# A change to a kernel

A Trainium2 kernel in raw Bass. Each change is traced through the code before it is run; then its result is given, and at the end why.

## The inputs

From the reference program:

~~~python
D_MODEL = 1024
BATCH = 1
SEQ = 512
DEPTH = 2
MIX_WIDTH = D_MODEL
MLA_WIDTH = D_MODEL // 2
SGU_WIDTH = D_MODEL // 4
POOL_WIDTH = D_MODEL // 4
MLA_HEADS = 4
V_HEAD = MLA_WIDTH // MLA_HEADS
QK_NOPE = 64
QK_ROPE = 32
QK_HEAD = QK_NOPE + QK_ROPE
Q_LORA = D_MODEL // 4
KV_LORA = D_MODEL // 8
ROPE_THETA = 10000.0
Q_BLOCK = 128
SGU_HEADS = 4
SGU_HEAD_DIM = SGU_WIDTH // SGU_HEADS
CHUNK = 128
POOL_WINDOWS = (2, 4, 8, 16)
POOL_GROUPS = len(POOL_WINDOWS)
POOL_GROUP_DIM = POOL_WIDTH // POOL_GROUPS
IN_WIDTH = Q_LORA + KV_LORA + QK_ROPE + 2 * SGU_WIDTH + POOL_WIDTH
FFN_HIDDEN = -(-8 * D_MODEL // (3 * 256)) * 256
EPS = 1e-6
HG_HEADS = 4
HG_HEAD_DIM = 128
HG_DIM = HG_HEADS * HG_HEAD_DIM
GLA_HEADS = 4
GLA_DK = 64
GLA_DV = 128
GLA_KDIM = GLA_HEADS * GLA_DK
GLA_VDIM = GLA_HEADS * GLA_DV
GLA_RANK = 16
GLA_TAU = 16.0
LA_CHUNK = 64
NSA_HEADS = 8
NSA_KV_GROUPS = 2
NSA_REP = NSA_HEADS // NSA_KV_GROUPS
NSA_DH = 64
NSA_DIM = NSA_HEADS * NSA_DH
SLC_BLK = 64
def setup_inputs(seed=0):
    out = dict(first_inputs(seed))
    for name, value in second_inputs(seed + 1).items():
        if name != "x":
            out[name + "_2"] = value
    return out
def setup_inputs(seed=0):
    import zlib
    import numpy as np
    out = dict(_drawn_inputs(seed))
    spreads = {}
    factors = {'g_mix_norm': 3.57,
     'g_q_lat': 8.0,
     'g_kv_lat': 4.229,
     'g_q_head': 7.56,
     'g_k_head': 8.0,
     'g_sgu_v': 26.944,
     'b_spatial': 8.0,
     'g_out_mla': 6.026,
     'g_out_sgu': 8.0,
     'g_out_pool': 8.0,
     'g_ffn_norm': 6.457,
     'norm1_g_2': 4.216,
     'hg_lb_2': 8.0,
     'hg_norm_g_2': 44.994,
     'gla_b_2': 4.319,
     'gla_norm_g_2': 43.733,
     'cmp_pos_k_2': 157.688,
     'cmp_pos_v_2': 123.098,
     'cmp_w1_k_2': 10.016,
     'cmp_w2_k_2': 9.751,
     'norm2_g_2': 19.251,
     'final_norm_g_2': 25.788,
     'cmp_w1_v_2': 2.724}
    for name, (base, spread) in spreads.items():
        noise = np.random.default_rng([zlib.crc32(name.encode()), seed]).standard_normal(out[name].shape)
        drawn = base * np.exp(spread * noise) if base else spread * noise
        out[name] = __import__('jax').numpy.asarray(drawn.astype(out[name].dtype))
    for name, factor in factors.items():
        out[name] = (out[name] * factor).astype(out[name].dtype)
    return out
~~~

## The kernel

This version passes the check below. Parts that the changes do not touch are left out, as marked.

~~~python
import math
from contextlib import ExitStack
import numpy as np
import concourse.bass as bass
from concourse import mybir
F32 = mybir.dt.float32
F32R = mybir.dt.float32r
I32 = mybir.dt.int32
U32 = mybir.dt.uint32
ACT = mybir.ActivationFunctionType
ALU = mybir.AluOpType
AX_X = mybir.AxisListType.X
P = 128
T = 512
NT = T // P
D = 1024
ND = D // P
LAYERS = 2
EPS = 1e-6
NEG = -1e30
TILE = 1024
RING = 3
# ... lines 23 to 25 left out
FFN_TILES = 3 * FB
PER1 = MIX1_TILES + FFN_TILES
PER2 = MIX2_TILES + FFN_TILES
BASE2 = LAYERS * PER1
# ... lines 30 to 33 left out
def columns(spec):
    out, at = {}, 0
# ... lines 36 to 39 left out
CONST, NCONST = columns([
# ... lines 41 to 45 left out
PAR1, NPAR1 = columns([
# ... lines 47 to 51 left out
NPAR = max(NPAR1, NPAR2)
class Signal:
    def __init__(self, sem, per, start=0):
        self.sem, self.per, self.start = sem, per, start
    def __call__(self, n, k):
        return self.sem, n * self.per + (self.start + k)
def build(nc, xT, pos, wstream, params, const, outT):
    ctx = ExitStack()
    with ctx:
        def sb(name, shape, dt=F32):
            return ctx.enter_context(nc.sbuf_tensor(name, shape, dt))
        def signal(name, per, start=0):
            return Signal(ctx.enter_context(nc.semaphore(name)), per, start)
        def later(first, per):
            return Signal(first.sem, per, first.start + LAYERS * first.per)
        x = sb("x", [P, ND, T])
        ring = sb("ring", [P, RING, TILE])
        cst = sb("cst", [P, NCONST])
        par = sb("par", [P, NPAR])
# ... lines 71 to 73 left out
        lbt = sb("lbt", [P, 40])
# ... lines 75 to 90 left out
        bank = [ctx.enter_context(nc.psum_tensor(f"bank{i}", [P, T], F32)) for i in range(8)]
# ... lines 92 to 101 left out
        def C(name, rows=slice(0, P)):
            return cst[rows, CONST[name]]
# ... lines 104 to 117 left out
        m1 = {name: view(at, *dims) for name, at, dims in [
# ... lines 119 to 126 left out
        mix = h
        m2 = {}
        at = 0
# ... lines 130 to 150 left out
        ksl = rope2
# ... lines 152 to 158 left out
        early = [(act_hi[:, 8 + 4 * s:10 + 4 * s, :].rearrange("p a t -> p (a t)"),
# ... lines 160 to 168 left out
        usq = view(13312, ND, T)
        def weights1(s):
            return early[s] if s < 2 else (w_hi[:, s % 2, :], w_lo[:, s % 2, :])
# ... lines 172 to 180 left out
        BEFORE = 29
        BY_SCALAR = BEFORE
        EARLY = 6
        OWN = ZS + EARLY - BY_SCALAR
        MERGE = [("gate", n) for n in range(EARLY, 12)] + [("branch", n) for n in range(6)] + \
# ... lines 186 to 188 left out
        NMERGE = len(MERGE)
        GATE_TILE = (39, 42, 45, 46, 47, 48)
        HIDDEN_TILE = (40, 41, 43, 44)
        slot = [ctx.enter_context(nc.semaphore(f"weights_in_slot{r}")) for r in range(RING)]
        s_const = ctx.enter_context(nc.semaphore("constants_loaded"))
        s_x0 = [ctx.enter_context(nc.semaphore(f"x_loaded{i}")) for i in range(ND // 2)]
        s_pos = ctx.enter_context(nc.semaphore("positions_and_columns_loaded"))
        s_one = ctx.enter_context(nc.semaphore("one_laid"))
        s_par = signal("params_loaded", 16)
# ... lines 198 to 200 left out
        x_ready = signal("residual_block_ready", ND)
        n_sq = signal("norm_squares", ND)
# ... lines 203 to 210 left out
        u_ready = signal("mixer_input_block_ready", ND)
# ... lines 212 to 218 left out
        gate_s = signal("gate_scaled", FB, 3)
        act_v = signal("ffn_hidden_value", FB)
        act_w = signal("ffn_hidden_scaled", FB)
        act_h = signal("ffn_hidden_high", FB)
        h_h = signal("ffn_input_high", ND)
# ... lines 224 to 235 stand in the diff
        wo_h = signal("w_out_input_high", ND)
        wo_r = signal("w_out_input_ready", ND)
        z_mm = signal("projection_product", 19)
        z_out = signal("projection_copied", 19)
        z_sq = signal("z1_squares", 4)
# ... lines 241 to 308 left out
        lb_s = ctx.enter_context(nc.semaphore("lower_bounds"))
        lb_e = ctx.enter_context(nc.semaphore("lower_bound_exps"))
# ... lines 311 to 381 left out
        def halves(a, m, which):
            return a.rearrange("p (g two m) -> p g two m", two=2, m=m)[:, :, which, :]
# ... lines 384 to 437 left out
        FREE2 = [(w2_split, k + 1) for k in range(BY_SCALAR)] + [(w2_l, 2 * k + 2) for k in range(ZS - BY_SCALAR)]
        for t in range(39, 49):
            FREE2.append((ch_mm, HIDDEN_TILE.index(t) + 1) if t in HIDDEN_TILE else
                         (w2_l, 2 * (ZS - BY_SCALAR + GATE_TILE.index(t)) + 2))
        FREE2 += [(w2_split, BY_SCALAR + i + 1) for i in range(NMERGE + ND)]
        assert len(FREE1) == MIX1_TILES and len(FREE2) == MIX2_TILES, (len(FREE1), len(FREE2))
        @block.sync
        def _(sp):
            def load(t, r):
                sp.dma_start(ring[:, r, :],
                             wstream[bass.ds(t, 1)].rearrange("a p n -> p (a n)")).then_inc(slot[r], 16)
            def params_in(n):
                sp.dma_start(par[:, :], params[bass.ds(n, 1)].rearrange("a p n -> p (a n)")).then_inc(s_par.sem, 16)
            def layer(l, nf, base, per, free):
                mix = len(free)
                def wait_product(t):
                    if t < 0:
                        sp.wait_ge(*w_split(nf, t + 1))
                    elif t < mix:
                        if free[t] == "pad":
                            sp.wait_ge(*tile_in(l, base, per, t))
                        else:
                            sem, k = free[t]
# ... lines 461 to 467 stand in the diff
                params_in(nf + 1)
                with sp.Fori(1, 11) as it:
# ... lines 470 to 485 stand in the diff
                    .then_inc(s_out, 16)
            sp.wait_ge(s_out, 16 * (ND // 2))
        @block.tensor
        def _(pe):
            def product(out, lhsT, rhs, start=True, stop=True):
                return pe.matmul(out, lhsT, rhs, start=start, stop=stop)
            ALL = slice(0, P)
            def token_sums(b, parts):
                for m in range(NT):
                    for i, (a, rows) in enumerate(parts):
                        last = product(b[:, m:m + 1], a[rows, m * P:m * P + P], C("ones", rows)[:, 0:1],
                                       i == 0, i == len(parts) - 1)
                return last
            def spread(b, r, rows=P):
                for m in range(NT):
                    last = product(b[0:rows, m * P:m * P + P], r[:, m:m + 1].broadcast_to([P, rows]), C("ident"))
                return last
            def norm_sum(n, parts):
                token_sums(bank[6], [(usq[:, j, :], ALL) for j in parts]).then_inc(n_ss.sem, 1)
# ... lines 505 to 507 left out
            def spread_heads(b, r, first, n):
# ... lines 509 to 520 left out
            def token_tile(pair_, blocks, cols, outs, coming=None):
                for n, k in enumerate(blocks):
                    if coming is not None:
                        pe.wait_ge(*u_ready(coming, max(k + 1, NT)))
# ... lines 525 to 546 left out
            def ffn(nf, norm_pass, nsq):
                def gate_up(g, r, it):
                    for w, (banks, used) in enumerate(((bank[0:3], gate_s), (bank[3:6], act_ready))):
                        pe.wait_ge(w_split.sem, nf * FFN_TILES + it * 6 + (w_split.start + 2 * g + w + 1))
                        pe.wait_ge(used.sem, nf * FB + it * RING + (used.start + g - 2))
                        first = w == 0 and g == 0
                        if first:
                            pe.wait_ge(*x_ready(norm_pass, 6))
# ... lines 555 to 560 left out
                        if first:
                            pe.wait_ge(*n_ac(norm_pass, ND - 2))
                            pe.wait_ge(*n_sq(norm_pass, ND))
# ... lines 564 to 573 left out
                def down(d, it, first=False):
                    pe.wait_ge(w_split.sem, nf * FFN_TILES + it * 6 + (w_split.start + 2 * FB + d + 1))
# ... lines 576 to 587 left out
                down(0, 0, first=True)
                with pe.Fori(0, 3) as it:
# ... lines 590 to 597 left out
                pe.wait_ge(*w_split(nf, FFN_TILES - 1))
# ... lines 599 to 604 left out
                pe.wait_ge(*w_split(nf, FFN_TILES))
                for j in range(4, ND):
                    tail(FB - 2, j)
                    tail(FB - 1, j)
            def mixer1(l):
                def z_wait(g):
# ... lines 611 to 619 stand in the diff
                    last.then_inc(z_mm.sem, 1)
                def values(part):
                    pe.wait_ge(*w1_split(l, 5 + part))
                    if part == 0:
                        pe.wait_ge(*z_out(l, 3))
                    outs = [bank[1 + m // 2][:, (m % 2) * 256:(m % 2) * 256 + 256] for m in range(NT)]
                    token_tile(weights1(4 + part), range(4 * part, 4 * part + 4), 256, outs).then_inc(z_mm.sem, 1)
                def lat_sum(i):
                    blocks = ((0, 1), (2,))[i]
                    pe.wait_ge(*z_sq(l, blocks[-1] + 1))
                    token_sums(bank[3 + i], [(m1["sqlat"][:, c, :], ALL) for c in blocks]).then_inc(lat_ss.sem, 1)
# ... lines 631 to 633 left out
                def head_sum(i):
                    pe.wait_ge(*hd_sq(l, (3, 5)[i]))
                    parts = ((0, 0), (1, 1), (2, 2)) if i == 0 else ((3, 0), (4, 1))
                    for m in range(NT):
                        for n, (c, ind) in enumerate(parts):
                            last = product(bank[6][:, 4 * m:4 * m + 4], m1["hsq"][:, c, m * P:m * P + P],
                                           C("ind")[:, 4 * ind:4 * ind + 4], n == 0, n == len(parts) - 1)
                    last.then_inc(hd_ss.sem, 1)
                def rotate(i):
                    pe.wait_ge(*hd_n(l, 3 * i + 3))
                    product(bank[(5, 3)[i]][:, :], C("rot1"), (qx, kx)[i][:, 2, :]).then_inc(hd_rot.sem, 1)
# ... lines 645 to 650 stand in the diff
                lat_sum(0)
                dense(3, 3)
                norm_spread(2 * l)
                lat_sum(1)
                pe.wait_ge(*z_sq(l, 4))
                token_sums(bank[5], [(m1["sqkr"], slice(0, 32))]).then_inc(kr_ss.sem, 1)
# ... lines 657 to 660 left out
                pe.wait_ge(*tile_in(l, 0, PER1, 6))
                pe.wait_ge(*lat_n(l, 2))
                for i in range(3):
                    z_wait(6 + i)
                    for c in range(2):
                        at = c * 384 + i * P
                        last = product(bank[(6 + i) % 3][:, :], ring[:, 6 % RING, at:at + P], m1["qlat"][:, c, :],
                                       c == 0, c == 1)
                    last.then_inc(z_mm.sem, 1)
                pe.wait_ge(*tile_in(l, 0, PER1, 7))
# ... lines 671 to 675 left out
                def value(m):
                    g = (11, 12, 14, 15)[m]
                    z_wait(g)
                    product(bank[g % 3][:, :], m1["kvlat"][:, m * P:m * P + P],
                            ring[:, 7 % RING, 256:768]).then_inc(z_mm.sem, 1)
# ... lines 681 to 702 left out
                def score_pair(w):
                    for t in range(NT):
                        step = NT * w + t
                        if step >= 2:
                            pe.wait_ge(*at_m(l, step - 1))
# ... lines 708 to 801 left out
            def mixer2(l):
# ... lines 803 to 1023 left out
                def pair_pv(w, blocks):
# ... lines 1025 to 1032 left out
                    at = 128 * win + 64 * (j // 2)
# ... lines 1034 to 1051 left out
                def merge_gate(i, n, blocks=range(ND)):
                    if 0 in blocks:
                        pe.wait_ge(*w2_split(l, BY_SCALAR + i + 1))
# ... lines 1055 to 1065 left out
                def merge_branches(i, n):
                    pe.wait_ge(*w2_split(l, BY_SCALAR + i + 1))
# ... lines 1068 to 1106 left out
                for i, (kind, n) in enumerate(MERGE):
                    if kind == "branch":
                        merge_branches(i, n)
                    elif i > 1:
                        merge_gate(i, n)
                pe.wait_ge(*mg_s(l, 24))
                w_out(l + LAYERS, l, lambda l, k: w2_split(l, BY_SCALAR + NMERGE + k), m_hi, m_lo, range(ND))
# ... lines 1114 to 1121 left out
                for st in range(NT):
                    last = product(pv_bank(head)[:, st * P:T], lin_value(head, st), ST[head % 2][:, st, st * P:T],
                                   st == 0, st == NT - 1)
                last.then_inc(ln_pv.sem, 1)
            def lin_sum(l, head):
# ... lines 1127 to 1140 stand in the diff
            norm_spread(8)
        @block.gpsimd
        def _(po):
            def times_one(out, a, n):
                return po.tensor_tensor(out, a, one.broadcast_to([P, n]), ALU.mult)
            def halves(raw, pair_, high, count, done):
                times_one(pair_[0], raw, TILE).then_inc(high.sem, 1)
                po.wait_ge(high.sem, count)
                po.tensor_tensor(pair_[1], raw, pair_[0].bitcast(F32), ALU.subtract).then_inc(done.sem, 1)
            def mixer1(l):
                for s in range(10 + ND):
                    t = s if s < 6 else s + 2
                    po.wait_ge(*tile_in(l, 0, PER1, t))
                    if s == 2:
                        po.wait_ge(*down_out(l, 0))
                    elif 4 <= s < 8:
                        po.wait_ge(*z_mm(l, s - 1))
                    elif s in (8, 9):
                        po.wait_ge(*z_mm(l, (14, 17)[s - 8]))
                    elif s in (10, 11):
# ... lines 1161 to 1167 stand in the diff
                    po.wait_ge(sem, v + it * (16 * 6 // RING))
                    if s == 2:
                        po.wait_ge(*down_out(l + LAYERS, 0))
                    elif 4 <= s < 17:
                        po.wait_ge(*y_mm(l, s - 1))
                    elif s >= 17:
                        po.wait_ge(y_mm.sem, l * y_mm.per + it * 6 + (y_mm.start + s + 1))
                    halves(ring[:, s % RING, :], weights2(s), w2_h, l * w2_h.per + it * 6 + (w2_h.start + s + 1), w2_split)
                def split_merge(i):
                    t = MERGE_TILE + i
                    po.wait_ge(*tile_in(l, BASE2, PER2, t))
                    if i < NMERGE + 2:
                        po.wait_ge(*merge_freed(l, i))
                    else:
                        po.wait_ge(*wo_mm(l + LAYERS, i - NMERGE - 1))
                    n = BY_SCALAR + i + 1
                    halves(ring[:, t % RING, :], (w_hi[:, i % 2, :], w_lo[:, i % 2, :]), w2_h,
                           l * w2_h.per + (w2_h.start + n), w2_split)
                for s in range(17):
                    split(s)
                with po.Fori(0, 2) as it:
# ... lines 1189 to 1192 left out
            def ffn(l, nf, base, mix, per):
                def split(s, it=0):
                    raw, w = ring[:, (mix + s) % RING, :], s % 2
                    sem, v = tile_in(l, base, per, mix + s)
                    po.wait_ge(sem, v + it * 32)
                    if s < 2:
                        po.wait_ge(*wo_mm(nf, ND - 1 + s))
                    elif s < 2 * FB + 2:
                        po.wait_ge(gu_mm.sem, nf * gu_mm.per + it * 6 + (s - 1))
                    else:
                        po.wait_ge(down_mm.sem, nf * down_mm.per + it * 6 + (s - 2 * FB - 1))
                    if s < FFN_TILES - 1:
                        halves(raw, (w_hi[:, w, :], w_lo[:, w, :]), w_h, nf * w_h.per + it * 6 + (s + 1), w_split)
                    else:
                        for n, done in enumerate((w_first, w_split)):
                            c = slice(n * TILE // 2, (n + 1) * TILE // 2)
                            times_one(w_hi[:, w, c], raw[:, c], TILE // 2).then_inc(w_h.sem, 1)
                            po.wait_ge(*w_h(nf, FFN_TILES + n))
                            po.tensor_tensor(w_lo[:, w, c], raw[:, c], w_hi[:, w, c].bitcast(F32), ALU.subtract)\
                                .then_inc(done.sem, 1)
                for s in range(2):
                    split(s)
                with po.Fori(0, 7) as it:
                    for s in range(2, 8):
                        split(s, it)
                for s in range(44, 46):
                    split(s)
                with po.Fori(0, 3) as it:
                    for s in range(46, 52):
                        split(s, it)
                for s in range(64, 66):
                    split(s)
            po.sem_inc(w_split.sem, w_split.start)
            po.memset(one[:, :], 1.0).then_inc(s_one, 1)
            po.wait_ge(s_one, 1)
            with po.Fori(0, LAYERS) as l:
                mixer1(l)
                ffn(l, l, 0, MIX1_TILES, PER1)
            with po.Fori(0, LAYERS) as l:
                mixer2(l)
                ffn(l, l + LAYERS, BASE2, MIX2_TILES, PER2)
        @block.scalar
        def _(sc):
            def eps(rows, name="eps"):
                return C(name, rows)
# ... lines 1238 to 1249 stand in the diff
                for j in range(ND):
                    sc.activation(usq[:, j, :], x[:, j, :], ACT.Square).then_inc(n_sq.sem, 1)
            def norm_std(n):
                sc.wait_ge(*n_ss(n, 1))
                std(std4, bank[6], 1.0 / D, n_sd)
            def ffn(n, nf, gains, nsq):
                for j in range(ND):
                    sc.wait_ge(*x_ready(n, j + 1))
                    sc.activation(h_hi[:, j, :], x[:, j, :], ACT.Copy, scale=gains[:, j:j + 1]).then_inc(h_h.sem, 1)
                    sc.activation(nsq[:, j, :], x[:, j, :], ACT.Square).then_inc(n_sq.sem, 1)
                sc.wait_ge(*n_ss(n, 1))
                std(std4, bank[7], 1.0 / D, n_sd)
                sc.wait_ge(*n_rs(n, 1))
                sc.activation(rstd[:, 0, :], bank[6][:, :], ACT.Copy).then_inc(n_rp.sem, 1)
                def gate(g, r, it):
                    sc.wait_ge(gate_s.sem, nf * FB + it * 3 + (gate_s.start + g + 1))
                    sc.activation(sil[:, r, :], sil[:, r, :], ACT.Silu).then_inc(silu.sem, 1)
                with sc.Fori(0, 7) as it:
                    for r in range(3):
                        gate(r, r, it)
                gate(FB - 1, 0, 0)
            def mixer1(l):
# ... lines 1272 to 1274 left out
                def copy_z(g, dst, square=None, rows=ALL, done=None):
                    sc.wait_ge(*z_mm(l, g + 1))
                    if square is not None:
                        sc.activation(square, bank[g % 3][rows, :], ACT.Square).then_inc(done.sem, 1)
# ... lines 1279 to 1328 left out
                def pair_out(w):
                    sc.wait_ge(*at_v(l, w + 1))
                    for e in range(2):
                        c = 2 * w + e
                        sc.activation(mixsq[:, c, :], bank[2 + e][:, :], ACT.Square).then_inc(mx_sq.sem, 1)
# ... lines 1334 to 1341 left out
                for b in range(2):
                    col = par[:, PAR1["pool_scale"]][:, b:b + 1]
                    sc.wait_ge(*pl_mm(l, b + 1))
                    sc.activation(mixsq[:, 6 + b, :], bank[6 + b][:, :], ACT.Square, scale=col).then_inc(pl_q.sem, 1)
                    sc.activation(mix[:, 6 + b, :], bank[6 + b][:, :], ACT.Copy, scale=col).then_inc(pl_o.sem, 1)
# ... lines 1347 to 1361 left out
            def mixer2(l):
# ... lines 1363 to 1489 left out
                def cmp_exp(p):
                    sc.wait_ge(*cs_d(l, p + 1))
                    sc.activation(cm[p % 2], cm[p % 2], ACT.Exp).then_inc(cs_e.sem, 1)
# ... lines 1493 to 1569 left out
                for n in range(EARLY + 1, 24):
                    gate_out(n)
                    if n == 17:
                        for j in range(4):
                            merged_high(j)
                    elif n == 20:
                        for j in (4, 5):
# ... lines 1577 to 1598 stand in the diff
            def mul(out, a, b):
                return ve.tensor_tensor(out, a, b, ALU.mult)
            def add(out, a, b):
                return ve.tensor_tensor(out, a, b, ALU.add)
            def inverse(done, out=rstd4, a=std4):
                ve.reciprocal(out, a).then_inc(done.sem, 1)
            def front(j):
                ve.wait_ge(*u_h(j[0], j[1] + 1))
                ve.tensor_tensor(u_lo[j[1]], bank[j[1]][:, :], u_hi[j[1]].bitcast(F32), ALU.subtract)\
                    .then_inc(u_ready.sem, 1)
            def squares_added(n, squares, total, j):
                ve.wait_ge(*n_sq(n, j + 1))
                if j > 1:
                    ve.wait_ge(*n_ac(n, j - 1))
                add(total[:, :] if j < ND - 2 else squares[:, 0, :], squares[:, 0, :] if j == 1 else total[:, :],
                    squares[:, j, :]).then_inc(n_ac.sem, 1)
            def w_out(n, nf, gains, nsq, joined=None):
                def low(j):
                    ve.wait_ge(*h_h(nf, j + 1))
                    ve.scalar_tensor_tensor(h_lo[:, j, :], x[:, j, :], gains[:, j:j + 1], h_hi[:, j, :].bitcast(F32),
                                            ALU.mult, ALU.subtract).then_inc(f_ready.sem, 1)
                    if 0 < j < ND - 1:
                        squares_added(n, nsq, bank[6], j)
                for j in range(ND):
                    if joined is not None:
                        joined(j)
                    else:
                        ve.wait_ge(*wo_mm(nf, j + 1))
                        add(x[:, j, :], x[:, j, :], out_bank(j)[:, :]).then_inc(x_ready.sem, 1)
# ... lines 1628 to 1634 stand in the diff
                    ve.wait_ge(*n_rp(nf, 1))
                    ve.wait_ge(gu_mm.sem, nf * gu_mm.per + it * 6 + (2 * g + 1))
                    ve.wait_ge(act_ready.sem, nf * FB + it * RING + (act_ready.start + g - 2))
                    mul(sil[:, r, :], bank[r][:, :], rstd[:, 0, :]).then_inc(gate_s.sem, 1)
                    ve.wait_ge(silu.sem, nf * FB + it * RING + (g + 1))
                    ve.wait_ge(gu_mm.sem, nf * gu_mm.per + it * 6 + (2 * g + 2))
                    if isinstance(it, int):
                        hi, lo = act_hi[:, g, :], act_lo[:, g, :]
                    else:
                        hi, lo = (a[:, bass.ds(it * 3 + g, 1), :].rearrange("p a t -> p (a t)")
                                  for a in (act_hi, act_lo))
                    mul(sil[:, r, :], sil[:, r, :], bank[3 + r][:, :]).then_inc(act_v.sem, 1)
                    ve.wait_ge(act_v.sem, nf * FB + it * 3 + (g + 1))
                    mul(sil[:, r, :], sil[:, r, :], bank[6][:, :]).then_inc(act_w.sem, 1)
                    ve.wait_ge(act_w.sem, nf * FB + it * 3 + (g + 1))
                    ve.tensor_scalar(hi, sil[:, r, :], 1.0, None, ALU.mult).then_inc(act_h.sem, 1)
                    ve.wait_ge(act_h.sem, nf * FB + it * 3 + (g + 1))
                    ve.tensor_tensor(lo, sil[:, r, :], hi.bitcast(F32), ALU.subtract).then_inc(act_ready.sem, 1)
                with ve.Fori(0, 7) as it:
                    for r in range(3):
                        hidden(r, r, it)
                hidden(FB - 1, 0, 0)
# ... lines 1657 to 1672 stand in the diff
                for hd in range(4):
                    w = par[:, PAR1["w_sp"]][:, hd * P:hd * P + P]
                    mul(w, w, C("causalT")).then_inc(sg_w.sem, 1)
                ve.wait_ge(*n_sd(2 * l, 1))
                ve.scalar_tensor_tensor(e4, std4, EPS, std4, ALU.mult, ALU.mult).then_inc(n_e.sem, 1)
# ... lines 1678 to 1681 left out
                def variance(out, ss, scale, done):
                    ve.scalar_tensor_tensor(out, ss, scale, e4, ALU.mult, ALU.add).then_inc(done.sem, 1)
# ... lines 1684 to 1704 left out
                def step(i):
                    steps[0] += 1
                    i.then_inc(pw.sem, 1)
                    ve.wait_ge(*pw(l, steps[0]))
# ... lines 1709 to 1735 left out
                def rope(i):
# ... lines 1737 to 1740 left out
                    mul(rope_t, bank[(5, 3)[i]][:, :], m1["sin"]).then_inc(hd_t.sem, 1)
                    mul(v, v, m1["cos"]).then_inc(hd_t.sem, 1)
                    ve.wait_ge(*hd_t(l, 2 * i + 2))
                    add(v, v, rope_t).then_inc(hd_r.sem, 1)
# ... lines 1745 to 1748 left out
                for m in range(NT):
                    ve.scalar_tensor_tensor(m1["v"][:, m, :], m1["v"][:, m, :], sg_rstd[:, m:m + 1],
                                            par[:, PAR1["g_sgu"]], ALU.mult, ALU.mult).then_inc(sg_v.sem, 1)
# ... lines 1752 to 1794 left out
                def low_part_of(n):
# ... lines 1796 to 1800 left out
                    else:
                        ve.scalar_tensor_tensor(mix_lo[c], bank[2 + c % 2][:, :], gain("g_out", c),
                                                mix_hi[c].bitcast(F32), ALU.mult, ALU.subtract).then_inc(wo_r.sem, 1)
# ... lines 1804 to 1814 left out
                for b in range(2):
# ... lines 1816 to 1822 left out
                    mul(v, v, m1["u"][:, b, :]).then_inc(sg_g.sem, 1)
# ... lines 1824 to 1837 left out
                def joined(j):
# ... lines 1839 to 1843 left out
                    if j < 2:
                        ve.wait_ge(*wo_a(l, j + 1))
                        add(x[:, j, :], x[:, j, :], rest_bank(j)[:, :]).then_inc(wo_b.sem, 1)
# ... lines 1847 to 1849 left out
                    else:
                        ve.wait_ge(*wo_a(l, j + 1))
                        add(x[:, j, :], x[:, j, :], heads()).then_inc(wo_b.sem, 1)
                        ve.wait_ge(*wo_mm(l, j + 1))
                        second = rest_bank(j)[:, :]
                    ve.wait_ge(*wo_b(l, j + 1))
# ... lines 1856 to 1863 stand in the diff
                ve.wait_ge(*n_rs(2 * l + 4, 1))
                for j in range(ND):
                    ve.scalar_tensor_tensor(low_part[:, j, :], x[:, j, :], par[:, PAR2["g_in"]][:, j:j + 1],
                                            bank[7][:, :], ALU.mult, ALU.mult).then_inc(hn.sem, 1)
                for j in range(ND):
                    ve.wait_ge(*hh_t(l, j + 1))
                    ve.tensor_tensor(h_lo[:, j, :], low_part[:, j, :], h_hi[:, j, :].bitcast(F32), ALU.subtract)\
                        .then_inc(hh_l.sem, 1)
                for n in range(2):
                    ve.tensor_copy(lbt[:, 32 + 4 * n:36 + 4 * n], lbt[:, bass.ds(l * 4 + (16 + 8 * n), 4)])\
                        .then_inc(lb_l.sem, 1)
                ve.wait_ge(*lb_l(l, 2))
                for i in range(4):
                    lb, om = lbt[:, 32 + i:33 + i], lbt[:, 36 + i:37 + i]
                    kk, f = m2["hk"][:, i, :], m2["hlf"][:, i, :]
                    ve.wait_ge(*y_out(l, Y["hf", i][0] + 1))
                    ve.tensor_scalar(kk, kk, om, None, ALU.mult).then_inc(hf_k.sem, 1)
                    ve.tensor_scalar(f, f, om, lb, ALU.mult, ALU.add).then_inc(hf_f.sem, 1)
                    ve.wait_ge(*hf_f(l, 2 * i + 1))
                    ve.tensor_scalar(f, f, 1e-19, None, ALU.max).then_inc(hf_f.sem, 1)
                for i in range(2):
# ... lines 1885 to 1889 left out
                    ve.tensor_scalar(f, f, 1 / 16, None, ALU.mult).then_inc(gl_f.sem, 1)
                def place(v, group0, heads):
                    for n, (hd, _, _) in enumerate(heads):
# ... lines 1893 to 1900 left out
                        at = CONST["ident"].start + v * P
# ... lines 1902 to 1920 left out
                def lin_out(hd):
# ... lines 1922 to 1925 left out
                    ve.scalar_tensor_tensor(y, pv_bank(hd)[:, :], g, y, ALU.mult, ALU.mult).then_inc(lo_y.sem, 1)
                def low(n, half):
                    s = ZS - 10 + n
                    t = stream_tile(s)
                    ve.wait_ge(*w2_a(l, 2 * (s - BY_SCALAR) + half + 1))
# ... lines 1931 to 1935 left out
                for u, q, k, lf, heads in LIN:
                    X = m2["X"]
                    ve.memset(X, 0.0).then_inc(ln_x0.sem, 1)
                    for v in range(1, 10):
# ... lines 1940 to 1949 left out
                        if v <= 8:
                            add(halves(X, m, 0), halves(X, m, 0), ends(lf, m, 1)).then_inc(ln_x.sem, 1)
# ... lines 1952 to 1954 left out
                        mul(compact(qo, m), halves(q, m, 1), compact(m2["Eq"][c9 % 2], m)).then_inc(ln_q.sem, 1)
                        if v <= 8:
                            ve.wait_ge(*ln_x(l, c8 + 1))
                            add(halves(lf, m, 1), halves(lf, m, 1), ends(lf, m, 0)).then_inc(ln_p.sem, 1)
                        if v >= 2:
                            mul(halves(ko, m, 0), halves(k, m, 0), compact(m2["Ek"][c8 % 2], m)).then_inc(ln_k.sem, 1)
# ... lines 1961 to 2035 left out
                ve.tensor_copy(mask[:, 3 * P:4 * P], C("negdiag")).then_inc(ns_z.sem, 1)
# ... lines 2037 to 2066 left out
                for w in range(9):
                    if w >= 1:
                        pair_scale(w - 1)
                    for step in steps_of(w):
                        ws, t = step // NT, step % NT
                        ve.wait_ge(*ns_s(l, step + 1))
# ... lines 2073 to 2091 left out
                def merged_low(j):
                    ve.wait_ge(*wo_h(l + LAYERS, j + 1))
                    ve.tensor_tensor(m_lo[j], m2["m"][:, j, :], m_hi[j].bitcast(F32), ALU.subtract)\
                        .then_inc(wo_r.sem, 1)
                for r in range(24):
# ... lines 2097 to 2103 left out
                    if b > 0:
# ... lines 2105 to 2107 left out
                        add(m, m, out).then_inc(br_a.sem, 1)
# ... lines 2109 to 2113 left out
                    elif r == 21:
                        merged_low(6)
                merged_low(7)
                w_out(2 * l + 5, l + LAYERS, par[:, PAR2["g_ffn"]], squares[2])
            ve.sem_inc(act_ready.sem, act_ready.start)
            ve.sem_inc(gate_s.sem, gate_s.start)
            ve.sem_inc(f_ready.sem, f_ready.start)
            ang, turns, pf = m1["sin"], m1["cos"], m1["tb"]
            ve.wait_ge(s_pos, 32)
            k = [0]
            def step(i):
# ... lines 2125 to 2161 stand in the diff
            lb_step(mul(lbt[:, 4:8], lbt[:, 4:8], lbt[:, 12:16]))
            lb_step(add(lbt[:, 8:12], lbt[:, 0:4], lbt[:, 4:8]))
# ... lines 2164 to 2180 stand in the diff
            ve.wait_ge(*s_par(4, 16))
            for j in range(ND):
                ve.scalar_tensor_tensor(h[:, j, :], x[:, j, :], par[:, PAR1["g_in"]][:, j:j + 1], bank[7][:, :],
                                        ALU.mult, ALU.mult).then_inc(o_ready.sem, 1)
def parts_of_two_pi():
    out, rest = [], 2 * math.pi
    for _ in range(4):
        e = math.floor(math.log2(rest))
        q = 2.0 ** (e - 7)
        out.append(math.floor(rest / q) * q)
        rest -= out[-1]
    return out
TWO_PI_PARTS = parts_of_two_pi()
def constants(hg_lb):
# ... lines 2195 to 2208 left out
    for m in range(P):
        at = m % 32
# ... lines 2211 to 2223 left out
    ang = t.astype(np.float32)[None] * inv.astype(np.float32)[:, None]
# ... lines 2225 to 2238 left out
    c[:, CONST["invfreq"]] = np.tile(f, 8)[:, None]
# ... lines 2240 to 2250 left out
def row_tiles(w):
    k, n = w.shape
    per = TILE // n
# ... lines 2254 to 2272 left out
def stream2(w_in, w1_k, w1_v, branches, w_out, gate, up, down):
    sizes = dict(hq=512, hf=512, hi=512, hog=512, gq=256, gk=256, gv=512, glr=16, gog=512, nq=512, nkc=128,
                 nvc=128, nks=128, nvs=128, nkw=128, nvw=128, ngate=24, mgate=3072)
    s, at = {}, 0
# ... lines 2277 to 2306 left out
def kernel(**inputs):
# ... lines 2308 to 2310 left out
    tiles, params = [], []
# ... lines 2312 to 2351 left out
~~~

## The check

Each version is built for the chip and then run in the instruction-level simulator with its race detector on. The run must end, and the outputs must be finite and agree with the reference within bounds. A version can fail by a data race, a semaphore race, a deadlock, NaN or inf, wrong values, a read of memory that it has not written, or a refusal by the build. The simulator fills memory that was never written with NaN and refuses most reads of bytes that still belong to an earlier tile.

## Change 1, to the kernel above

~~~diff
--- before.py
+++ after.py
@@ -224,12 +224,12 @@
         w_h = signal("weight_tile_high", FFN_TILES + 1)
         w_split = signal("weight_tile_split", FFN_TILES, RING)
         w_first = signal("last_tile_first_half_split", 1)
-        w1_h = signal("mixer_tile_high", 10 + ND)
-        w1_split = signal("mixer_tile_split", 10 + ND)
-        w2_h = later(w1_h, BY_SCALAR + NMERGE + ND)
+        w1_h = signal("mixer_tile_high", 11 + ND, 1)
+        w1_split = signal("mixer_tile_split", 11 + ND, 1)
+        w2_h = Signal(w1_h.sem, BY_SCALAR + NMERGE + ND, LAYERS * w1_h.per)
         w2_a = signal("filler_half_high", 2 * OWN)
         w2_l = signal("filler_half_split", 2 * OWN)
-        w2_split = later(w1_split, BY_SCALAR + NMERGE + ND)
+        w2_split = Signal(w1_split.sem, BY_SCALAR + NMERGE + ND, LAYERS * w1_split.per)
         hn = signal("h_normed", ND)
         hh_t = signal("h_high_made", ND)
         hh_l = signal("h_low_ready", ND)
@@ -461,7 +461,7 @@
                             sp.wait_ge(*sem(l, k))
                     else:
                         sp.wait_ge(*w_split(nf, t - mix + 1))
-                for t in range(mix + 2 * RING):
+                for t in range(RING, mix + 2 * RING):
                     wait_product(t - RING)
                     load(l * per + (base + t), t % RING)
                 sp.wait_ge(*f_ready(nf, ND))
@@ -470,16 +470,29 @@
                     for r in range(6):
                         sp.wait_ge(w_split.sem, nf * FFN_TILES + it * 6 + (w_split.start + r - RING + 1))
                         load(l * per + it * 6 + (base + mix + r), r % RING)
+            def next_layer(nf, at):
+                for t in range(RING):
+                    sp.wait_ge(*w_split(nf, t - RING + 1))
+                    load(at + t, t)
+            def x_in(j):
+                sp.dma_start(x[:, j:j + 2, :].rearrange("p a t -> p (a t)"), xT[:, j * T:(j + 2) * T])\
+                    .then_inc(s_x0[j // 2], 16)
+            sp.dma_start(par[:, PAR1["g_in"]], params[0, :, PAR1["g_in"]]).then_inc(s_x0[0], 16)
             sp.dma_start(m1["ta"].bitcast(I32), pos).then_inc(s_pos, 16)
             sp.dma_start(cst[:, COLUMNS], const[:, COLUMNS]).then_inc(s_pos, 16)
-            params_in(0)
-            for j in range(0, ND, 2):
-                sp.dma_start(x[:, j:j + 2, :].rearrange("p a t -> p (a t)"), xT[:, j * T:(j + 2) * T])\
-                    .then_inc(s_x0[j // 2], 16)
+            x_in(0)
+            load(0, 0)
+            for j in range(2, ND, 2):
+                x_in(j)
+            load(1, 1)
+            load(2, 2)
             with sp.Fori(0, LAYERS) as l:
                 layer(l, l, 0, PER1, FREE1)
-            with sp.Fori(0, LAYERS) as l:
+                next_layer(l + 1, l * PER1 + PER1)
+            for l in range(LAYERS):
                 layer(l, l + LAYERS, BASE2, PER2, FREE2)
+                if l < LAYERS - 1:
+                    next_layer(l + LAYERS + 1, BASE2 + (l + 1) * PER2)
             for j in range(0, ND, 2):
                 sp.wait_ge(*o_ready(0, j + 2))
                 sp.dma_start(outT[:, j * T:(j + 2) * T], h[:, j:j + 2, :].rearrange("p a t -> p (a t)"))\
@@ -611,9 +624,11 @@
                     if g >= 3:
                         pe.wait_ge(*z_out(l, g - 2))
                 def dense(g, s):
-                    pe.wait_ge(*w1_split(l, s + 1))
+                    pe.wait_ge(*w1_split(l, s + 1 if g else 0))
                     z_wait(g)
                     for k in range(ND):
+                        if g == 0 and k == ND // 2:
+                            pe.wait_ge(*w1_split(l, 1))
                         if g == 0:
                             pe.wait_ge(*u_ready(l, k + 1))
                         last = block_product(bank[g % 3][:, :], weights1(s), k, u_hi[k], u_lo[k], k == 0, k == ND - 1)
@@ -645,6 +660,7 @@
                 dense(0, 0)
                 dense(1, 1)
                 dense(2, 2)
+                pe.wait_ge(s_const, 16)
                 pe.wait_ge(*n_ac(2 * l, ND - 2))
                 pe.wait_ge(*n_sq(2 * l, ND))
                 norm_sum(2 * l, (0, ND - 1))
@@ -1127,14 +1143,12 @@
                 pe.wait_ge(*lo_y(l, head + 1))
                 token_sums(pv_bank(head), [(sq[:, head % 2, :], ALL)]).then_inc(lo_ss.sem, 1)
             pe.sem_inc(down_out.sem, down_out.start)
-            pe.wait_ge(s_const, 16)
             with pe.Fori(0, LAYERS) as l:
                 mixer1(l)
                 ffn(l, 2 * l + 1, squares[1])
             with pe.Fori(0, LAYERS) as l:
                 mixer2(l)
                 ffn(l + LAYERS, 2 * l + 5, squares[2])
-            pe.wait_ge(*u_ready(2 * LAYERS, ND))
             pe.wait_ge(*n_ac(8, ND - 2))
             pe.wait_ge(*n_sq(8, ND))
             norm_sum(8, (0, ND - 1))
@@ -1161,7 +1175,15 @@
                         po.wait_ge(*z_mm(l, 18 + s - 10))
                     elif s >= 12:
                         po.wait_ge(*wo_mm(l, s - 11))
-                    halves(ring[:, t % RING, :], weights1(s), w1_h, l * w1_h.per + (s + 1), w1_split)
+                    if s == 0:
+                        for n in range(2):
+                            c = slice(n * TILE // 2, (n + 1) * TILE // 2)
+                            times_one(early[0][0][:, c], ring[:, 0, c], TILE // 2).then_inc(w1_h.sem, 1)
+                            po.wait_ge(*w1_h(l, n))
+                            po.tensor_tensor(early[0][1][:, c], ring[:, 0, c], early[0][0][:, c].bitcast(F32),
+                                             ALU.subtract).then_inc(w1_split.sem, 1)
+                    else:
+                        halves(ring[:, t % RING, :], weights1(s), w1_h, l * w1_h.per + (w1_h.start + s + 1), w1_split)
             def mixer2(l):
                 def split(s, it=0):
                     sem, v = tile_in(l, BASE2, PER2, s)
@@ -1238,12 +1260,17 @@
             def std(out, b, scale, done, eps_name="eps"):
                 sc.activation(out, b[:, 0:NT], ACT.Sqrt, bias=eps(ALL, eps_name), scale=scale).then_inc(done.sem, 1)
             ALL = slice(0, P)
-            def front(n, nf, tables=False):
-                sc.wait_ge(*s_par(nf, 16))
+            def front(n, nf, first=False):
+                if not first:
+                    sc.wait_ge(*s_par(nf, 16))
                 for j in range(ND):
                     g = par[:, PAR1["g_in"]][:, j:j + 1]
-                    sc.wait_ge(*x_ready(n, j + 1))
-                    if tables and j == 2:
+                    if not first:
+                        sc.wait_ge(*x_ready(n, j + 1))
+                    elif j % 2 == 0:
+                        sc.wait_ge(s_x0[j // 2], 16 if j else 32)
+                    if first and j == 4:
+                        sc.dma_start(par[:, ND:NPAR], params[0, :, ND:NPAR]).then_inc(s_par.sem, 16)
                         sc.dma_start(cst[:, TABLES], const[:, TABLES]).then_inc(s_const, 16)
                     sc.activation(bank[j][:, :], x[:, j, :], ACT.Copy, scale=g)
                     sc.activation(u_hi[j], x[:, j, :], ACT.Copy, scale=g).then_inc(u_h.sem, 1)
@@ -1577,22 +1604,25 @@
                             merged_high(j)
                 for j in (6, 7):
                     merged_high(j)
+            sc.wait_ge(lb_s, 3)
+            sc.activation(lbt[:, 0:8], lbt[:, 0:8], ACT.Exp).then_inc(lb_e, 1)
             front(0, 0, True)
-            sc.wait_ge(s_const, 16)
             sc.wait_ge(s_rope, 9)
             sc.activation(m1["cos"], m1["sin"], ACT.Sin, scale=0.5).then_inc(s_ropea, 1)
             sc.wait_ge(s_ropea, 1)
             sc.activation(m1["sin"], m1["sin"], ACT.Sin).then_inc(s_ropea, 1)
-            sc.wait_ge(lb_s, 3)
-            sc.activation(lbt[:, 0:8], lbt[:, 0:8], ACT.Exp).then_inc(lb_e, 1)
             with sc.Fori(0, LAYERS) as l:
                 mixer1(l)
                 ffn(2 * l + 1, l, par[:, PAR1["g_ffn"]], squares[1])
                 front(2 * l + 2, l + 1)
-            with sc.Fori(0, LAYERS) as l:
+            for l in range(LAYERS):
                 mixer2(l)
                 ffn(2 * l + 5, l + LAYERS, par[:, PAR2["g_ffn"]], squares[2])
-                front(2 * l + 6, l + LAYERS + 1)
+                if l < LAYERS - 1:
+                    front(2 * l + 6, l + LAYERS + 1)
+            for j in range(ND):
+                sc.wait_ge(*x_ready(8, j + 1))
+                sc.activation(usq[:, j, :], x[:, j, :], ACT.Square).then_inc(n_sq.sem, 1)
             norm_std(8)
         @block.vector
         def _(ve):
@@ -1628,7 +1658,7 @@
                     if j > 0:
                         low(j - 1)
                 low(ND - 1)
-            def ffn(n, nf):
+            def ffn(n, nf, last=False):
                 ve.wait_ge(*n_sd(n, 1))
                 inverse(n_rc)
                 def hidden(g, r, it):
@@ -1657,16 +1687,19 @@
                 for j in range(ND):
                     ve.wait_ge(*down_out(nf, j + 1))
                     add(x[:, j, :], x[:, j, :], bank[j][:, :]).then_inc(x_ready.sem, 1)
-                    if j > 0:
+                    if not last and j > 0:
                         front((nf + 1, j - 1))
-                front((nf + 1, ND - 1))
+                    elif last and j > 1:
+                        squares_added(n + 1, usq, bank[0], j - 1)
+                if not last:
+                    front((nf + 1, ND - 1))
+                    for j in range(1, ND - 1):
+                        squares_added(n + 1, usq, bank[5], j)
             def mixer1(l):
                 def gain(name, j, rows=slice(0, P)):
                     return par[rows, PAR1[name]][:, j:j + 1]
                 def normed(out, src, g, rs, sig):
                     ve.scalar_tensor_tensor(out, src, g, rs, ALU.mult, ALU.mult).then_inc(sig.sem, 1)
-                for j in range(1, ND - 1):
-                    squares_added(2 * l, usq, bank[5], j)
                 ve.memset(amask[:, 0:3 * P], 0.0).then_inc(at_z.sem, 1)
                 ve.tensor_copy(amask[:, 3 * P:4 * P], C("negdiag")).then_inc(at_z.sem, 1)
                 ve.wait_ge(*s_par(l, 16))
@@ -1856,8 +1889,6 @@
                     add(x[:, j, :], x[:, j, :], second).then_inc(x_ready.sem, 1)
                 w_out(2 * l + 1, l, par[:, PAR1["g_ffn"]], squares[1], joined)
             def mixer2(l):
-                for j in range(1, ND - 1):
-                    squares_added(2 * l + 4, usq, bank[5], j)
                 ve.wait_ge(*s_par(l + LAYERS, 16))
                 ve.wait_ge(*n_sd(2 * l + 4, 1))
                 inverse(n_rc)
@@ -2125,37 +2156,21 @@
                 k[0] += 1
                 i.then_inc(s_rope, 1)
                 ve.wait_ge(s_rope, k[0])
-            def x_landed(j):
-                ve.wait_ge(s_x0[j // 2], 16)
-                ve.sem_inc(x_ready.sem, 2)
-            step(ve.tensor_copy(pf, m1["ta"].bitcast(I32)))
-            step(ve.tensor_scalar(ang, pf, C("invfreq"), None, ALU.mult))
-            x_landed(0)
-            step(ve.tensor_scalar(turns, ang, 1 / (2 * math.pi), 12582912.0, ALU.mult, ALU.add))
-            step(ve.tensor_scalar(turns, turns, 12582912.0, None, ALU.subtract))
-            x_landed(2)
-            x_landed(4)
-            for part in TWO_PI_PARTS[:2]:
-                step(ve.scalar_tensor_tensor(ang, turns, -part, ang, ALU.mult, ALU.add))
-            x_landed(6)
-            for part in TWO_PI_PARTS[2:]:
-                step(ve.scalar_tensor_tensor(ang, turns, -part, ang, ALU.mult, ALU.add))
-            step(ve.tensor_scalar(ang, ang, 3.1415925, -3.1415925, ALU.min, ALU.max))
-            for j in range(ND):
-                front((0, j))
-            ve.memset(ksl[:, :, :], 0.0)
-            ve.wait_ge(s_const, 16)
             a, b = C("lb")[:, 0:4], C("lb")[:, 4:8]
             ve.tensor_tensor(lbt[:, 8:12], a, b, ALU.max).then_inc(lb_s, 1)
             ve.wait_ge(lb_s, 1)
             ve.tensor_tensor(lbt[:, 0:4], a, lbt[:, 8:12], ALU.subtract).then_inc(lb_s, 1)
             ve.tensor_tensor(lbt[:, 4:8], b, lbt[:, 8:12], ALU.subtract).then_inc(lb_s, 1)
-            ve.wait_ge(lb_e, 1)
             n = [3]
             def lb_step(i):
                 n[0] += 1
                 i.then_inc(lb_s, 1)
                 ve.wait_ge(lb_s, n[0])
+            step(ve.tensor_copy(pf, m1["ta"].bitcast(I32)))
+            step(ve.tensor_scalar(ang, pf, C("invfreq"), None, ALU.mult))
+            step(ve.tensor_scalar(turns, ang, 1 / (2 * math.pi), 12582912.0, ALU.mult, ALU.add))
+            step(ve.tensor_scalar(turns, turns, 12582912.0, None, ALU.subtract))
+            ve.wait_ge(lb_e, 1)
             lb_step(add(lbt[:, 8:12], lbt[:, 0:4], lbt[:, 4:8]))
             lb_step(ve.reciprocal(lbt[:, 12:16], lbt[:, 8:12]))
             lb_step(mul(lbt[:, 0:4], lbt[:, 0:4], lbt[:, 12:16]))
@@ -2164,17 +2179,27 @@
             lb_step(ve.tensor_tensor(lbt[:, 16:20], lbt[:, 0:4], lbt[:, 0:4], ALU.subtract))
             lb_step(ve.tensor_tensor(lbt[:, 20:24], lbt[:, 8:12], lbt[:, 0:4], ALU.subtract))
             lb_step(ve.tensor_scalar(lbt[:, 24:32], lbt[:, 16:24], -1.0, 1.0, ALU.mult, ALU.add))
+            for part in TWO_PI_PARTS[:2]:
+                step(ve.scalar_tensor_tensor(ang, turns, -part, ang, ALU.mult, ALU.add))
+            for j in range(ND):
+                front((0, j))
+            ve.sem_inc(x_ready.sem, ND)
+            for part in TWO_PI_PARTS[2:]:
+                step(ve.scalar_tensor_tensor(ang, turns, -part, ang, ALU.mult, ALU.add))
+            step(ve.tensor_scalar(ang, ang, 3.1415925, -3.1415925, ALU.min, ALU.max))
+            for j in range(1, ND - 1):
+                squares_added(0, usq, bank[5], j)
+            ve.memset(ksl[:, :, :], 0.0)
+            ve.wait_ge(s_const, 16)
             ve.wait_ge(s_ropea, 2)
             step(mul(turns, turns, turns))
             step(ve.tensor_scalar(turns, turns, -2.0, 1.0, ALU.mult, ALU.add))
             with ve.Fori(0, LAYERS) as l:
                 mixer1(l)
                 ffn(2 * l + 1, l)
-            with ve.Fori(0, LAYERS) as l:
+            for l in range(LAYERS):
                 mixer2(l)
-                ffn(2 * l + 5, l + LAYERS)
-            for j in range(1, ND - 1):
-                squares_added(8, usq, bank[5], j)
+                ffn(2 * l + 5, l + LAYERS, l == LAYERS - 1)
             ve.wait_ge(*n_sd(8, 1))
             inverse(n_rc)
             ve.wait_ge(*n_rs(8, 1))
~~~

### Trace

Step 1. Inventory, in diff order.
- Signals: `w1_h`, `w1_split` get per 19, start 1; `w2_h`, `w2_split` are built from `LAYERS * per`.
- `layer` (sync): first three ring loads move to `next_layer` or the prologue.
- Sync prologue: `g_in` columns onto `s_x0[0]`, full `params_in(0)` gone, loads 0, 1, 2 interleaved with x; second layer loop unrolled in Python.
- Tensor: `dense(0)` waits by halves; `s_const` wait moves behind `dense(2, 2)`; final `u_ready` wait removed.
- GpSimd: tile 0 split in two 512-column halves.
- Scalar: `front(first)` waits `s_x0`, issues the rest of `par`; lb Exp moves ahead; second loop unrolled; last front becomes eight Squares into `usq`.
- Vector: `squares_added` moves to the end of `ffn`; last pass uses `bank[0]`; prologue reordered; `x_ready` gets one increment of `ND`.

Step 2. Mixer split counts. GpSimd runs s = 0..17; s = 0 increments twice, the rest once, so 2 + 17 = 19 = per. `w1_h(0, 0)` = 1 and `w1_h(0, 1)` = 2 match the two `times_one`. For s = 1 the count is 1 + 1 + 1 = 3, for s = 17 it is 19. Layer 1, s = 0 waits 20, the first increment after 19. `w1_split(l, 1)` = 2 means both halves, so a ring release by k+1 keeps its meaning. After two layers the count is 38, and `w2_split` starts at 2 × 19 = 38 with no stray 1. `later` would have given 39; the explicit `Signal` avoids that.

Step 3. Half waits on the PE. `dense(0, 0)` waits `w1_split(l, 0)` = 1, then at k = 4 waits 2. The halves are columns 0:512 and 512:1024. Eight k blocks in a 1024 tile are 128 wide, so k = 0..3 lies in the first half; `block_product`'s indexing is left out. The low half is written after the `w1_h` wait, and its completion signals the split.

Step 4. Ring loads. FB = 22, FFN_TILES = 66. `layer` loads t = 3..mix+5, then ten trips of 6, reaching mix+65. `next_layer(l + 1, l * PER1 + PER1)` waits `w_split(l+1, -2..0)`, the former `wait_product(-3..-1)` values, and loads tiles 0..2 of the next layer. At l = 1 this is nf 2 and tile 2·PER1 = BASE2. In the second part l = 0 gives nf 3 and BASE2+PER2; l = 1 loads nothing more. At the start slots are empty, so no wait is owed. Each slot sees the same number of loads in the same order. `bass.ds` with an integer was already used by `params_in(0)`.

Step 5. Parameters. `s_x0[0]` receives 16 from `g_in` and 16 from x blocks 0, 1; the scalar waits 32 at j = 0, the full total of the two DMAs that share this semaphore. j = 2, 4, 6 wait 16. The remaining columns start at `ND`; this needs `g_in` to be columns 0..7, whose definition is left out. `s_par` reaches 16 from the scalar's DMA. Could `params_in(1)` fill that wait? It comes after `f_ready(0, ND)`, which vector produces after its own `s_par(0, 16)` wait. Scalar lost its wait yet reads `pool_scale`: it waits `pl_mm`; PE reaches it after the norm spread, fed by vector's inverse, which sits behind the `s_par` wait. Ordered.

Step 6. Constants. `C("lb")` is now read after `s_pos` 32 rather than `s_const`. Whether `lb` is in `COLUMNS` is left out; narrow columns such as `invfreq` are there. PE's first printed use of `ones` and `ident` is after the moved `s_const` wait. Scalar's eps reads follow `n_ss` from PE, hence also `s_const`.

Step 7. Prologue cycle test. Vector raises `lb_s` to 3, does four rope steps, waits `lb_e`. Scalar waits 3, does Exp, then `front(0)` with only DMA waits. Vector finishes lb steps (counting from 4), two parts, eight fronts, then parts to `s_rope` = 4+2+2+1 = 9. Scalar's squares precede its wait for 9, so `squares_added(0)` is fed; then Sin gives `s_ropea` 2. No cycle. `x_ready` gains 8, the same as four twos, and vector's x accesses follow `u_h`, which follows `s_x0`.

Step 8. A lost order: formerly the first `x_ready` came after the step `ang = pf * invfreq`, so scalar's writes of `u_hi` and `usq` followed vector's reads of `ta` and `tb`. Now scalar is ordered only after `lb_s` 3, ahead of both steps. Does `u_hi` or `usq` (`view(13312, ND, T)`) overlap `ta` or `tb`? The offsets are left out. This stays an open risk without a printed conflict.

Step 9. Final pass. Vector at j = 2..7 calls `squares_added(8, usq, bank[0], j-1)`, indices 1..6: six `n_ac` increments, as PE's `n_ac(8, 6)` requires. Index 1 writes `bank[0]`: it waits `n_sq(8, 2)`, which needs `x_ready(8, 2)`, issued after the j = 0 read of `bank[0]`; `down_out(nf, 1)` marks PE finished with it. PE then works on other banks. Index 6 lands in `usq` 0, and `norm_sum` reads 0 and 7 after eight `n_sq`. `bank[6]` is overwritten only after `n_ac` 6, whose chain passes the j = 6 read. Removing `u_ready(4, ND)` matches the removed last fronts.

Step 10. Last-pass `usq` is written before all down products end. `tail(FB - 2, j)` and `tail(FB - 1, j)` still read activation blocks 20, 21 for banks 4..7. Whether `usq` overlaps those is unseen. If the two activation arrays were packed from zero, `usq` would be blocks 26..33 and the tail blocks 20, 21, 42, 43: no clash, though this layout is a supposition.

Step 11. Other `squares_added` calls, for the even passes: ffn(1) gives pass 2, ffn(3) pass 4, ffn(5) pass 6, prologue pass 0, final 8. Every even pass occurs once, with `bank[5]` used after all fronts have read their banks. The unrolled `mixer2` takes integer l; printed uses are additions, multiplications and `bass.ds`.

Step 12. Weighing. All printed counts close. The riskiest new access is scalar's early write of `u_hi`/`usq` against `ta`/`tb`, followed by early `usq` writes in the last tail; neither overlap is shown. In the printed code the last-pass bank reuse is closed by `down_out` and `n_sq`. The forecast is a pass, with a race the main alternative.

Verdict before the run: it passes the check (chance of passing: 70 in 100).

### Result

The version passed the check. It also gave the right result on a Trainium2 chip.

## Why change 1 passed

A near version failed with a data race:

~~~text
RaceCondition: Single-core race (core 0)
READ(cst) without proper synchronization with prior op WRITE(cst) that updates constants_loaded to 16, but this READ only waited on constants_loaded >= 0. The prior op is SDMA packets on HWDGE queue of Activation (qActDynamicHW) engines 0,1,2,3,4,5,6,7,8,9,10,11,12,13,14,15 (#1 on engine 0).
Prior Instruction I-9231 : ACT DMACopy out=[dt.float32@cst_set:[[2873, 128], [1, 2824]]] in=[dt.float32@const_set:[[2873, 128], [1, 2824]]] queue=qActDynamicHW mode=Copy oob_is_err=True cce_op=AluOpType.bypass single_packet=False ant_dge_precooked=True  update:S[constants_loaded]+=16
[cut]
~~~

From that version to this one:

~~~diff
--- before.py
+++ after.py
@@ -227,8 +227,8 @@
         w1_h = signal("mixer_tile_high", 11 + ND, 1)
         w1_split = signal("mixer_tile_split", 11 + ND, 1)
-        w2_h = later(w1_h, BY_SCALAR + NMERGE + ND)
+        w2_h = Signal(w1_h.sem, BY_SCALAR + NMERGE + ND, LAYERS * w1_h.per)
         w2_a = signal("filler_half_high", 2 * OWN)
         w2_l = signal("filler_half_split", 2 * OWN)
-        w2_split = later(w1_split, BY_SCALAR + NMERGE + ND)
+        w2_split = Signal(w1_split.sem, BY_SCALAR + NMERGE + ND, LAYERS * w1_split.per)
         hn = signal("h_normed", ND)
         hh_t = signal("h_high_made", ND)
@@ -2191,4 +2191,5 @@
                 squares_added(0, usq, bank[5], j)
             ve.memset(ksl[:, :, :], 0.0)
+            ve.wait_ge(s_const, 16)
             ve.wait_ge(s_ropea, 2)
             step(mul(turns, turns, turns))
~~~

The easiest place to break is the vector engine's first use of the late constant columns. The scalar queue starts `sc.dma_start(cst[:, TABLES], const[:, TABLES])` inside `front`, as before but at j = 4 instead of j = 2, and its own `sc.wait_ge(s_const, 16)` is gone. Vector then enters `mixer1`, where `C("negdiag")` and `C("causalT")` are read. The closing line is `ve.wait_ge(s_const, 16)`, after `ve.memset(ksl[:, :, :], 0.0)`.

The near version lacks that line. It also still builds `w2_h` and `w2_split` with `later`, which would start their counts at 39 where 38 increments have been made (Step 2); that second difference touches neither `cst` nor `s_const`, so it is not the reported race. Its message names the scalar queue's DMA of 2824 of the 2873 columns of `cst` and a READ that waited only on `constants_loaded >= 0`. The reader is not named; likely it is vector's `ve.tensor_copy(amask[:, 3 * P:4 * P], C("negdiag"))`. The remaining `ve.wait_ge(s_ropea, 2)` orders vector behind scalar instructions issued after the DMA, not behind its landing. In the old kernel both scalar and vector waited for `s_const`.

The deciding rule is in the Trainium skill's DMA page: data has landed only when the full increment of 16 has arrived. The message applies that rule. The chip gave the right result for this version; the near version on a chip is not run.

The trace in hindsight. The forecast was right, but on partial reasons. Step 6 followed `s_const` through PE and scalar only. It never listed vector's reads of `C("negdiag")` and `C("causalT")`, and Step 7 passed over `ve.wait_ge(s_const, 16)`, so the line that matters was not tested. 

Steps 3, 5, 6, 8 and 10 rested on left-out lines, and Step 10 also on a supposed layout. The clean run shows no race or failure from the early `u_hi` and `usq` writes, the `ND` column split, `lb` among the early columns, or the last tail. The message puts 2824 columns in the late DMA, which leaves 49 for the early one if the two together cover `cst`.

To carry over. When a constants load is issued at another point and one engine's completion wait is removed or moved, list the first read of those columns on every engine and find a wait for the full DMA count before each. A semaphore raised by compute instructions issued after the DMA does not show that it landed, unless their engine was already ordered behind the DMA's full count.
